# A change to a kernel

A Trainium2 kernel in raw Bass. Each change is traced through the code before it is run; then its result is given, and at the end why.

## The inputs

From the reference program:

~~~python
D_MODEL = 1024
BATCH = 1
SEQ = 1024
DEPTH = 2
CHUNK = 64
Q_BLOCK = 128
HEAD_DIM = 64
ROT_DIM = HEAD_DIM // 4
ROPE_THETA = 500000.0
EPS = 1e-6
N_FOX_HEADS = 8
N_DSA_HEADS = 8
N_IDX_HEADS = 8
IDX_DIM = 64
TOPK_MAX = 256
FOX_W = N_FOX_HEADS * HEAD_DIM
DSA_W = N_DSA_HEADS * HEAD_DIM
EVEN_SIZES = (FOX_W, FOX_W, FOX_W, N_FOX_HEADS,
              DSA_W, HEAD_DIM, HEAD_DIM,
              N_IDX_HEADS * IDX_DIM, IDX_DIM, N_IDX_HEADS)
EVEN_IN = FOX_W * 3 + N_FOX_HEADS + DSA_W + 2 * HEAD_DIM + N_IDX_HEADS * IDX_DIM + IDX_DIM + N_IDX_HEADS
EVEN_MIX = FOX_W + DSA_W
N_SWA_HEADS = 16
N_SWA_KV = 2
WINDOW = 128
WINDOW_CHUNKS = WINDOW // CHUNK
ODD_SIZES = (N_SWA_HEADS * HEAD_DIM, N_SWA_KV * HEAD_DIM, N_SWA_KV * HEAD_DIM)
ODD_IN = N_SWA_HEADS * HEAD_DIM + 2 * N_SWA_KV * HEAD_DIM
ODD_MIX = N_SWA_HEADS * HEAD_DIM
D_FF = 2816
CONV_W = 3
N_EVEN = (DEPTH + 1) // 2
N_ODD = DEPTH // 2
kernel_name = 'hybrid_fox_dsa_swa_convffn'
F32 = jnp.float32
def setup_inputs(seed: int = 0) -> dict:
    key = jax.random.key(seed)
    ks = jax.random.split(key, 16)
    n = jax.random.normal
    x = n(ks[0], (BATCH, SEQ, D_MODEL), F32)
    positions = (jax.random.randint(ks[1], (BATCH, 1), 0, 4096)
                 + jnp.arange(SEQ)[None, :]).astype(jnp.int32)
    norm_gains = 1.0 + 0.05 * n(ks[2], (DEPTH, 4, D_MODEL), F32)
    even_w_in = n(ks[3], (N_EVEN, D_MODEL, EVEN_IN), F32) * D_MODEL ** -0.5
    even_b_forget = 3.0 + 0.5 * n(ks[4], (N_EVEN, N_FOX_HEADS), F32)
    even_w_out = n(ks[5], (N_EVEN, EVEN_MIX, D_MODEL), F32) * EVEN_MIX ** -0.5
    odd_w_qkv = n(ks[6], (N_ODD, D_MODEL, ODD_IN), F32) * D_MODEL ** -0.5
    odd_sinks = 0.5 * n(ks[7], (N_ODD, N_SWA_HEADS), F32)
    odd_w_out = n(ks[8], (N_ODD, ODD_MIX, D_MODEL), F32) * ODD_MIX ** -0.5
    ffn_w_in = n(ks[9], (DEPTH, D_MODEL, 2 * D_FF), F32) * D_MODEL ** -0.5
    ffn_conv_w = n(ks[10], (DEPTH, CONV_W, 2 * D_FF), F32) * CONV_W ** -0.5
    ffn_conv_b = 0.01 * n(ks[11], (DEPTH, 2 * D_FF), F32)
    ffn_w_out = n(ks[12], (DEPTH, D_FF, D_MODEL), F32) * D_FF ** -0.5
    return {'x': x, 'positions': positions, 'norm_gains': norm_gains,
            'even_w_in': even_w_in, 'even_b_forget': even_b_forget, 'even_w_out': even_w_out,
            'odd_w_qkv': odd_w_qkv, 'odd_sinks': odd_sinks, 'odd_w_out': odd_w_out,
            'ffn_w_in': ffn_w_in, 'ffn_conv_w': ffn_conv_w, 'ffn_conv_b': ffn_conv_b,
            'ffn_w_out': ffn_w_out}
def setup_inputs(seed=0):
    import zlib
    import numpy as np
    out = dict(_drawn_inputs(seed))
    spreads = {}
    factors = {'odd_sinks': 8.0, 'ffn_conv_b': 4.343}
    for name, (base, spread) in spreads.items():
        noise = np.random.default_rng([zlib.crc32(name.encode()), seed]).standard_normal(out[name].shape)
        drawn = base * np.exp(spread * noise) if base else spread * noise
        out[name] = __import__('jax').numpy.asarray(drawn.astype(out[name].dtype))
    for name, factor in factors.items():
        out[name] = (out[name] * factor).astype(out[name].dtype)
    return out
~~~

## The kernel

This version passes the check below. Parts that the changes do not touch are left out, as marked.

~~~python
from contextlib import ExitStack
from itertools import accumulate
import numpy as np
import concourse.bass as bass
from concourse import mybir
F32 = mybir.dt.float32
F32R = mybir.dt.float32r
BF16 = mybir.dt.bfloat16
I32 = mybir.dt.int32
U32 = mybir.dt.uint32
ALU = mybir.AluOpType
ACT = mybir.ActivationFunctionType
AX = mybir.AxisListType
P = 128
T = 1024
D = 1024
KT = D // P
TB = T // P
HALF = 512
HD = 64
CHUNK = 64
# ... lines 22 to 25 left out
NH = 8
# ... lines 27 to 32 left out
C_OQ, C_OK, C_OV = 0, 1024, 1152
K_ID, K_TRI, K_SWA, K_DSA1, K_CHUNK = 0, 128, 256, 512, 640
K_FREQ, K_EPS, K_ONE, K_NROW, K_BIT, K_END = 768, 769, 770, 771, 780, 812
def constants():
# ... lines 37 to 42 left out
    kk = np.arange(2 * P)[None, :] // CHUNK - 2
# ... lines 44 to 56 left out
class Stage:
    used = []
    def __init__(self, nc, name):
        self.nc, self.name, self.ctx = nc, name, ExitStack()
# ... lines 61 to 66 left out
    def ps(self, name, shape):
        return self.ctx.enter_context(self.nc.psum_tensor(f"{self.name}_{name}", shape, F32))
    def sem(self, name):
        Stage.used.append(self.nc.alloc_semaphore(f"{self.name}_{name}"))
        return Stage.used[-1]
# ... lines 72 to 76 left out
class Halves:
    def __init__(self, hi, lo):
        self.hi, self.lo = hi, lo
# ... lines 80 to 104 left out
def in_order(text):
    return [(w.rstrip("0123456789"), int(w[len(w.rstrip("0123456789")):])) for w in text.split()]
# ... lines 107 to 113 left out
class FrontWeights:
# ... lines 115 to 117 left out
    EARLY = 2
    def __init__(self, st, w):
        self.raw = [st.sb(f"raw{s}", [P, KT, P], side="right") for s in range(2)]
        self.w_hi, self.w_lo = st.sb("w_hi", [P, 4, KT, P], F32R, side="right"), st.sb("w_lo", [P, 4, KT, P], F32R, side="right")
        self.prod = [st.ps(f"prod{s}", [P, T]) for s in range(2)]
        self.w_in = [st.sem(f"w_in{s}") for s in range(2)]
        self.hi_done, self.lo_done, self.prod_done = st.sem("hi_done"), st.sem("lo_done"), st.sem("prod_done")
        self.turns_in = st.sem("turns_in")
        self.w = w.rearrange("(k p) c -> p k c", p=P)
# ... lines 127 to 146 left out
    def lo(self, pool, n):
        pool.wait_ge(self.hi_done, n + 1)
        for k in range(0, KT, 2):
            lo = pool.tensor_tensor(self.w_lo[:, n % 4, k:k + 2], self.raw[n % 2][:, k:k + 2], self.w_hi[:, n % 4, k:k + 2].bitcast(F32), ALU.subtract)
# ... lines 151 to 156 left out
def setup_stage(nc, block, g, x, positions, norm_gains, conv_w, conv_b, b_forget, consts, gain, act, fw):
    with Stage(nc, "setup") as st:
# ... lines 159 to 162 left out
        rows = st.sb("rows", [88, 4, P])
# ... lines 164 to 167 left out
        ps = [st.ps(f"ps{i}", [P, KT, P]) for i in range(2)]
# ... lines 169 to 260 left out
        def _(dve):
            steps = [0]
# ... lines 263 to 321 left out
def even_front_stage(nc, block, g, fw, act, fqk, dq, fv, kk, dv, iw, isc, packs, select, rounds, pre, heads):
    N_KEY, N_MISC, N_IQ, N_FQK, N_DQ, N_FV = fw.N_KEY, fw.N_MISC, fw.N_IQ, fw.N_FQK, fw.N_DQ, fw.N_FV
    ROPED = [N_KEY] + [N_IQ + i for i in range(4)] + [N_DQ + i for i in range(4)]
    BLOCKS = range(2, TB)
    NB = len(BLOCKS)
    steps = [(h, b) for h in range(NH) for b in BLOCKS]
# ... lines 328 to 344 left out
    with Stage(nc, "front") as st:
# ... lines 346 to 356 left out
        H = [slice(h * HALF, (h + 1) * HALF) for h in range(2)]
# ... lines 358 to 492 left out
        def _(pool):
# ... lines 494 to 536 left out
            for c in range(0, T, T // 4):
                w = slice(c, c + T // 4)
                lo = pool.tensor_tensor(pre.k_lo[1][own, w], heads[1][2][own, w], pre.k_hi[1][own, w].bitcast(F32), ALU.subtract)
# ... lines 540 to 703 left out
    pre.hi_done, pre.lo_done, pre.bias_in, pre.fv_done, pre.fv_taken = pre_hi, pre_lo, pre_bias, fv_done, fv_taken
FIRST_ROPED = 13
SIGNS_BY_TILE = (0, 2, 4, 6, 8, 10, 12, 14, 16, 18, 20)
EARLY_ROUNDS = 26
KB = 1024
class OddFront:
    N_KEY, N_Q, N_V, N_ALL = 0, 1, 9, 10
    ROPED = list(range(9))
    COLUMN = [C_OK] + [C_OQ + P * i for i in range(8)] + [C_OV]
    PAIRS, ROWS = 4, 8
# ... lines 714 to 718 left out
    EARLY = 2
    def __init__(self, nc, g, st, base, act, new_act, w, sinks, early, w_mix, mix_rows, x_src, x_mid, gains, ps, stats, x_in, x_out, gain_in,
                 sq1, iv1, sq2, iv2, mixed, summed, h_ready):
        self.nc, self.g, self.act, self.new_act = nc, g, act, new_act
        self.w, self.sinks, self.w_mix, self.mix_rows = w, sinks, w_mix, mix_rows
        self.x_src, self.x_mid, self.gains, self.ps = x_src, x_mid, gains, ps
# ... lines 725 to 727 left out
        def at(nm, shape, dt, offset):
            return nc.alloc_sbuf_tensor_at(f"odd_{nm}", shape, dt, offset=offset)
        K = base
        self.mhi = [at(f"mhi{k}", [P, D], F32R, K + 4 * KB * k) for k in range(KT)]
        self.mraw = [at(f"mraw{k}", [P, D], F32, K + 32 * KB + 4 * KB * k) for k in range(KT)]
        self.mlo = [at(f"mlo{k}", [P, D], F32R, K + 32 * KB + 4 * KB * k) for k in range(KT)]
        W = K + 64 * KB
        self.raw = [at(f"raw{i}", [P, KT, P], F32, W + 4 * KB * (2 + i)) for i in range(2)]
# ... lines 736 to 758 left out
        rows = [self.ROWS, self.PAIRS]
# ... lines 760 to 769 left out
        self.w_in, self.sink_in = [st.sem(f"w_in{s}") for s in range(2)], st.sem("sink_in")
# ... lines 771 to 780 left out
        self.o_turned, self.o_hi_done, self.o_lo_done = st.sem("o_turned"), st.sem("o_hi_done"), st.sem("o_lo_done")
# ... lines 782 to 794 left out
    def where(self, n):
# ... lines 796 to 821 left out
    def sync(self, sp, load_up):
# ... lines 823 to 849 left out
        rows = self.x_src.rearrange("(b p) d -> b p d", p=P)
# ... lines 851 to 979 left out
    def gpsimd(self, pool):
# ... lines 981 to 988 left out
        for k in range(1, KT, 2):
            pool.wait_ge(self.m_hi, k + 1)
            for c in range(0, D, D // 4):
                w = slice(c, c + D // 4)
                lo = pool.tensor_tensor(self.mlo[k][:, w], self.mraw[k][:, w], self.mhi[k][:, w].bitcast(F32), ALU.subtract)
# ... lines 994 to 1013 left out
    def tensor(self, pe):
        N_KEY, N_V, N_Q, N_ALL, NG = self.N_KEY, self.N_V, self.N_Q, self.N_ALL, self.NG
        act, ident = self.act, self.g.const[:, K_ID:K_ID + P]
        H = [slice(h * HALF, (h + 1) * HALF) for h in range(2)]
# ... lines 1018 to 1256 left out
class Selection:
    ROUNDS = 31
    ORDER = (7, 2, 6, 3, 5, 4)
    BLOCKS = range(2, TB)
    BY_SIGN = (7, 6, 5)
    BY_COUNT = (4, 2, 3)
    def __init__(self, st, g, isc):
        nb = TB - 2
        self.g, self.isc, self.nb, self.n = g, isc, nb, 0
        self.rank = self.eq = None
        self.junk = [st.sb(f"junk{i}", [P, w], BF16, side="right") for i, w in enumerate((T, WIDTH[4]))]
        self.cnt, self.need, self.sgn, self.ok = (st.sb(x, [P, nb], side="right") for x in ("cnt", "need", "sgn", "ok"))
        self.need_early, self.minus = (st.sb(x, [P, nb], side="right") for x in ("need_early", "minus"))
        self.cand, self.upd = (st.sb(x, [P, nb], U32, side="right") for x in ("cand", "upd"))
        self.done, self.minus_ready, self.signed = st.sem("select_step"), st.sem("minus_ready"), st.sem("signed")
# ... lines 1272 to 1427 left out
class EarlyHeads:
    def __init__(self, nc, k_at, q_at, bias_at):
        def at(nm, shape, dt, offset):
            return nc.alloc_sbuf_tensor_at(f"pre_{nm}", shape, dt, offset=offset)
        self.k_hi = [at(f"k_hi{i}", [P, T], F32R, k_at + 4 * KB * i) for i in range(2)]
        self.k_lo = [at(f"k_lo{i}", [P, T], F32R, k_at + 4 * KB * (2 + i)) for i in range(2)]
        self.q = [at(f"q{i}", [P, T], F32R, q_at + 4 * KB * i) for i in range(2)]
        self.negc = [at(f"negc{i}", [P, T], F32, bias_at + 4 * KB * i) for i in range(2)]
# ... lines 1436 to 1442 stand in the diff
    last = [j - 1 for j in first[1:]] + [NPARTS - 1]
    RING, TURNS, AHEAD, EXP_AHEAD, NP, ROWS, GRP = 4, 2, 6, 4, 6, 8, 4
    BEHIND, PT = 2, 4
    HEADS = len(heads)
    FOX_PARTS = first[TB * NH]
    KEYS_AFTER = 4
    fox = lambda n: steps[n]["h"] < NH
    by_dve = [not fox(n) and c > 0 for n, c, e in parts]
    dve_upto = [sum(by_dve[:j + 1]) for j in range(NPARTS)]
    with Stage(nc, "mix") as st:
# ... lines 1453 to 1461 left out
        assert nc.sbuf_base <= pre.bias_at
        k_lo.append(nc.alloc_sbuf_tensor_at("mix_k_lo2", [P, T], F32R, offset=spare[0]))
        select.rank, select.eq = (nc.alloc_sbuf_tensor_at(f"mix_{x}", [P, T], F32, offset=at) for x, at in zip(("rank", "eq"), spare[1:]))
        S_ready, S_taken, exp_done, T_ready = (st.sem(x) for x in ("S_ready", "S_taken", "exp_done", "T_ready"))
        copied_act, copied_dve, summed, rs_ready, O_taken = (st.sem(x) for x in ("copied_act", "copied_dve", "summed", "rs_ready", "O_taken"))
        hi_packed, lo_packed, key_hi, key_lo, k_hi_packed, k_lo_packed = (
# ... lines 1468 to 1473 stand in the diff
        work = [0] + list(accumulate(select.chore_work(i, rounds) for i in range(chores)))
        due = [sum(w * spare_time[-1] < work[-1] * t for w in work[:-1]) for t in spare_time]
# ... lines 1476 to 1483 left out
        def pack_head_hi(act, h, what):
            x, r, k = heads[h]
            own, other = halves(r)
            if what == "own":
                act.wait_ge(S_ready, last[TB * (h - 1) - 1] + 1)
                act.activation(k_hi[h % 2][own, :], k[own, :], ACT.Copy).then_inc(k_hi_packed, 1)
            elif what == "other":
                act.activation(k_hi[h % 2][other, :], k[own, :], ACT.Copy).then_inc(k_hi_packed, 1)
# ... lines 1492 to 1494 left out
        def pack_sparse_keys(act, r):
            act.activation(k_hi[2][HD * r:HD * r + HD, :], dsa_keys, ACT.Copy).then_inc(key_hi, 1)
        def pack_head_lo(engine, h):
# ... lines 1498 to 1500 left out
            if h < NH:
                engine.wait_ge(k_hi_packed, 2 * (h - 2) + 1)
                own, other = halves(r)
                for i, to in enumerate((own, other)):
                    for c in range(0, T, T // 4):
                        w = slice(c, c + T // 4)
                        lo = engine.tensor_tensor(k_lo[h % 2][to, w], k[own, w], k_hi[h % 2][own, w].bitcast(F32), ALU.subtract)
# ... lines 1508 to 1528 left out
        def _(sp):
            sp.wait_ge(pre.fv_done, TB)
            for h in range(1, NH):
# ... lines 1532 to 1537 stand in the diff
            pool.wait_ge(pre.lo_done, 5)
            pool.wait_ge(first_other, 1)
            for c in range(0, T, T // 4):
                w = slice(c, c + T // 4)
                lo = pool.tensor_tensor(k_lo[1][other, w], heads[1][2][own, w], k_hi[1][own, w].bitcast(F32), ALU.subtract)
            lo.then_inc(first_other, 1)
            for h in range(2, HEADS):
                pack_head_lo(pool, h)
                if h == KEYS_AFTER:
                    pool.wait_ge(key_hi, 2)
                    for r in range(2):
                        pool.tensor_tensor(k_lo[2][HD * r:HD * r + HD, :], dsa_keys, k_hi[2][HD:P, :].bitcast(F32), ALU.subtract).then_inc(key_lo, 1)
            pool.wait_ge(lo_packed, HEADS - 2)
        @block.tensor
        def _(pe):
            def scores(j):
                n, c, e = parts[j]
                h, b, ks = steps[n]["h"], steps[n]["b"], key_slot(steps[n]["h"])
                if j == first[TB * h] and h < 2:
                    pe.wait_ge(pre.hi_done, h + 6)
                    pe.wait_ge(pre.lo_done, h + 4)
# ... lines 1559 to 1564 left out
                if j >= RING:
                    pe.wait_ge(S_taken, j - RING + 1)
# ... lines 1567 to 1591 left out
            pe.wait_ge(pre.fv_taken, TB)
# ... lines 1593 to 1599 left out
            pe.wait_ge(S_taken, NPARTS)
# ... lines 1601 to 1605 left out
        def _(act):
            def exp(n):
                nk = steps[n]["nk"]
                act.wait_ge(S_taken, last[n] + 1)
                act.activation(prob[:, n % NP, 0:nk], prob[:, n % NP, 0:nk], ACT.Exp,
                               bias=low[:, n % ROWS, last[n] - first[n]:last[n] - first[n] + 1], scale=-1.0).then_inc(exp_done, 1)
            def copy(j):
# ... lines 1613 to 1616 left out
                act.activation(pT[:, j % PT, 0:e - c], TR[j % TURNS][:, 0:e - c], ACT.Copy).then_inc(copied_act, 1)
            done = 0
            for j in range(NPARTS):
# ... lines 1620 to 1625 stand in the diff
                        pack_sparse_keys(act, h)
                    else:
                        pack_head_hi(act, h, what)
# ... lines 1629 to 1634 left out
        def _(dve):
            def bias_max(j):
# ... lines 1637 to 1641 left out
                if fox(n) and n % TB == 0 and n:
                    dve.wait_ge(negc_in[steps[n]["h"] % 2], 16 * ((steps[n]["h"] + 1) // 2))
                if i:
                    dve.wait_ge(S_taken, j)
                elif TB * NH + 2 <= n < TB * NH + TB:
                    select.settle(dve)
                dve.tensor_tensor_reduce(prob[:, n % NP, c:e], S[j % RING][:, 0:e - c], bias(n, c, e), -0.125,
                                         low[:, n % ROWS, i - 1:i] if i else BIG, ALU.add, ALU.min,
                                         low[:, n % ROWS, i:i + 1]).then_inc(S_taken, 1)
# ... lines 1651 to 1656 left out
            def normalise(grp):
# ... lines 1658 to 1661 left out
                dve.reciprocal(inv, sums[:, :, HD:HD + 1]).then_inc(rs_ready, 1)
                dve.wait_ge(rs_ready, grp + 1)
                dve.tensor_tensor(x["o"][:, x["b"]:x["b"] + GRP, x["col"]:x["col"] + HD], sums[:, :, 0:HD],
                                  inv.to_broadcast([P, GRP, HD]), ALU.mult).then_inc(O_taken, 1)
            dve.wait_ge(pre.bias_in, 16)
            groups = chore = 0
# ... lines 1668 to 1673 stand in the diff
                if 0 <= j - AHEAD < NPARTS and by_dve[j - AHEAD]:
                    copy(j - AHEAD)
                while groups < N // GRP and last[groups * GRP + GRP - 1] + AHEAD + BEHIND <= j:
# ... lines 1677 to 1688 stand in the diff
    NP = 7 * NS
    A11, S2, S1, S3, A12, S4, A22 = range(7)
    DT = FT // 2
# ... lines 1692 to 1700 stand in the diff
        t = nc.alloc_sbuf_tensor_at(f"{name}_{nm}", shape, dt, offset=offset)
        size = int(np.prod(shape[1:])) * (2 if dt == BF16 else 4)
        ends[0] = max(ends[0], offset + size)
        return t
    if odd_mixer:
        G, SMALL, RING, Y, RAW = base, base + 90 * KB, base + 90 * KB + 512, base + 114 * KB + 512, base + 122 * KB + 512
        odd_input, act = act, act_halves(nc, "odd_act", base + 130 * KB + 512)
    else:
        RING, RAW, Y, G = base, base + 24 * KB, base + 32 * KB, base + 40 * KB
        SMALL = base + 128 * KB
# ... lines 1711 to 1724 left out
    w_slots = [G + 56 * KB, G + 60 * KB] + [RING + 8 * KB * (c % 3) + 4 * KB * i for c in range(NT_UP - 3, NT_UP) for i in range(2)]
    NW, NB = len(w_slots), 8
    s_hi = [at(f"s_hi{i}", [P, QUARTER, P], F32R, a) for i, a in enumerate(w_slots)]
    s_lo = [at(f"s_lo{i}", [P, QUARTER, P], F32R, a + 2 * KB) for i, a in enumerate(w_slots)]
    w_sum = [at(f"w_sum{i}", [P, QUARTER, P], F32, G + 64 * KB + 2 * KB * i) for i in range(2)]
    up = {x: at(f"up_{x}", [P, T], F32, G + 68 * KB + 4 * KB * i) for i, x in enumerate("gv")}
    merged = at("merged", [P, HALF], F32, G + 76 * KB)
# ... lines 1732 to 1739 stand in the diff
            self.x = [at(f"x{i}{nm}", [P, D], F32, ring + 4 * KB * i) for i in range(2)]
            self.junk = at(f"junk{nm}", [P, D], BF16, ring + 8 * KB)
            self.h = [at(f"h{i}{nm}", [P, D], F32, th + 4 * KB * i) for i in range(2)]
    R = HALF_OF
    n_mid = Norm("m", G + 64 * KB, G + 72 * KB, Y)
    n_out = Norm("o", G + 22 * KB, G + 30 * KB, RAW)
    last_x = None if onward else at("x_last", [P, D], F32, RING + 4 * KB)
# ... lines 1747 to 1754 left out
    NR = 4
    raw_ring = [at(f"draw{i}", [P, HALF], F32, RAW + 2 * KB * i) for i in range(NR)]
    a11, a21, a22, a12 = quarters = [at(f"a{x}", [P, DT, HALF], F32, G + 22 * KB * i) for i, x in enumerate(("11", "21", "22", "12"))]
    s4_lo, s4_hi = (at(f"s4_{x}", [P, DT, HALF], F32R, G + a * KB) for a, x in ((0, "lo"), (44, "hi")))
    wt = at("wt", [P, DT, HALF], F32, R)
    c2 = at("c2", [P, TB // 2, D], F32, R + 32 * KB)
    c11 = at("c11", [P, TB // 2, HALF], F32, Y)
    raw_up = [at(f"raw{i}", [P, KT, P], F32, RAW + 4 * KB * i) for i in range(2)]
    raw_pair[1] = dict(zip("gv", raw_up))
# ... lines 1764 to 1770 stand in the diff
    wo = w_out[layer]
    off = {"g": 0, "v": FT}
    tapw = lambda x, t, i: g.conv[:, (layer * 3 + t) * 2 * FT + off[x] + i:(layer * 3 + t) * 2 * FT + off[x] + i + 1]
    biasw = lambda x, i: g.conv[:, 6 * 2 * FT + layer * 2 * FT + off[x] + i:6 * 2 * FT + layer * 2 * FT + off[x] + i + 1]
    rows_of = lambda t: t.rearrange("(b p) d -> b p d", p=P)
    ident = g.const[:, K_ID:K_ID + P]
    with Stage(nc, name) as st:
        st.sb("arena", [P, (194 * KB + 512 if odd_mixer else 129 * KB) // 4])
        raw_in = [st.sem(f"raw_in{i}") for i in range(2 if odd_mixer else 4)]
        gain_in = [st.sem(f"gain_in{i}") for i in range(2)]
        x_in, x_out = [st.sem(f"x_in{i}") for i in range(2)], [st.sem(f"x_out{i}") for i in range(2)]
        if not odd_mixer:
            mhi_done, mlo_done, rt1, rt2 = st.sem("mhi_done"), st.sem("mlo_done"), st.sem("rt1"), st.sem("rt2")
            o_turned, o_hi, o_lo = st.sem("o_turned"), st.sem("o_hi"), st.sem("o_lo")
# ... lines 1785 to 1801 left out
        row_in, wt_in = [st.sem(f"row_in{i}") for i in range(NR)], [st.sem(f"wt_in{i}") for i in range(4)]
# ... lines 1803 to 1807 left out
        tail_in, tail_out = (None, None) if onward else (st.sem("tail_in"), st.sem("tail_out"))
        out_sq1, out_rt1, out_iv1, out_mixed, out_summed = (st.sem(f"out_{x}") for x in ("sq1", "rt1", "iv1", "mixed", "summed"))
        out_gained = st.sem("out_gained")
        out_sq2, out_rt2, out_iv2, out_h, out_turned, out_hi, out_lo = (st.sem(f"out_{x}") for x in ("sq2", "rt2", "iv2", "h", "turned", "hi", "lo"))
# ... lines 1812 to 1818 stand in the diff
        MIXES = 0 if odd else TB
        if ahead:
            next_in, next_hi, next_lo = [st.sem(f"next_in{i}") for i in range(2)], st.sem("next_hi"), st.sem("next_lo")
            next_raw = [at(f"next_raw{i}", [P, KT, P], F32, unit(2 + i)) for i in range(2)]
            next_w = [[at(f"next_{part}{i}", [P, KT, P], F32R, unit(u + j)) for i, u in enumerate((0, 4))] for j, part in enumerate(("hi", "lo"))]
# ... lines 1824 to 1848 left out
        def wait_row(eng, q):
            eng.wait_ge(row_in[q % NR], 16 * (q // NR + 1))
# ... lines 1851 to 1853 left out
        def wait_quarter(eng, i):
            sems, u = (gated_in, NEAR.index(i)) if i < 2 * DT else (far_in, i - 2 * DT)
# ... lines 1856 to 1864 left out
        for q in range(-1, steps_of(P3)):
            early = {P7: "t3", P6: "t2", P4: "t4", P5: "t1"}.get((q + 1) // DT)
# ... lines 1867 to 1887 left out
        def weight_of(r, q):
            raw = raw_pair[raw_set(r)]
            return {A11: raw["g"][:, 0:QUARTER, :], A12: raw["g"][:, QUARTER:KT, :], S4: raw["g"][:, QUARTER:KT, :],
                    S3: raw["v"][:, 0:QUARTER, :], A22: raw["v"][:, QUARTER:KT, :], S1: w_sum[0][:], S2: w_sum[1][:]}[q]
        with nc.Block() as block:
            @block.sync
            def _(sp):
# ... lines 1895 to 1898 left out
                def load_x(n):
# ... lines 1900 to 1905 left out
                    src = rows_of(x_src if n < TB else x_mid)[n % TB]
                    sp.dma_start((n_mid if n < TB else n_out).x[n % 2][:], src).then_inc(x_in[n % 2], 16)
                def load_up(u):
                    if u >= 2:
                        sp.wait_ge(up_lo, u - 1)
# ... lines 1911 to 1917 stand in the diff
                    if r >= 2:
                        sp.wait_ge(s_lo_done, 7 * (r - 1))
                    elif raw_set(r) == 0:
                        wait_act(sp)
                    for j, x in enumerate("gv"):
# ... lines 1923 to 1929 left out
                def load_row(q):
# ... lines 1931 to 1937 left out
                    sp.dma_start(raw_ring[q % NR][:], wo[r * P:(r + 1) * P, c]).then_inc(row_in[q % NR], 16)
                def load_wt(j):
# ... lines 1940 to 1943 left out
                    sp.dma_start(wt[:, j, :], wo[(DT + j) * P:(DT + j + 1) * P, H[1]]).then_inc(wt_in[j % 4], 16)
                def load_quarter(i):
# ... lines 1946 to 1956 left out
                    sems, u = (gated_in, NEAR.index(i)) if x < 2 else (far_in, i - 2 * DT)
                    if u >= 4:
# ... lines 1959 to 1970 stand in the diff
                    load_gains(0, n_mid, gains[0], gains[1])
                    load_up(0)
# ... lines 1973 to 2025 left out
                if not onward:
                    sp.wait_ge(step_done, steps_of(P3))
                    sp.dma_start(last_x[:], rows_of(x_mid)[TB - 1]).then_inc(tail_in, 16)
# ... lines 2029 to 2035 left out
            def _(sc):
                def first(n, src):
# ... lines 2038 to 2040 left out
                    sc.activation(std1[:, n:n + 1], ss1[:, n:n + 1], ACT.Sqrt, bias=g.const[:, K_EPS:K_EPS + 1],
                                  scale=1.0 / D).then_inc(rt1, 1)
                def store_x(n):
                    sc.wait_ge(summed, n + 1)
                    sc.dma_start(rows_of(x_mid)[n], n_mid.x[n % 2][:]).then_inc(x_out[n % 2], 16)
                def second(n):
# ... lines 2047 to 2049 left out
                    sc.activation(std2[:, n:n + 1], ss2[:, n:n + 1], ACT.Sqrt, bias=g.const[:, K_EPS:K_EPS + 1],
                                  scale=1.0 / D).then_inc(rt2, 1)
                def split_h(n, src):
# ... lines 2053 to 2059 stand in the diff
                def step_hi(q):
                    p, j = divmod(q, DT)
                    if p < P3:
# ... lines 2063 to 2075 left out
                        sc.activation(a_slot(q)[0], a_source(q), ACT.Copy).then_inc(a_hi, 1)
# ... lines 2077 to 2090 left out
                    sc.activation(b_slot(q)[0], b_source(q), ACT.Copy).then_inc(b_hi, 1)
                    if p in (P5, P2) and (q - steps_of(P5)) % 2 == 0:
# ... lines 2093 to 2095 left out
                        sc.activation(s4_hi[:, n, :], a11[:, n, :], ACT.Copy).then_inc(s4_hi_done, 1)
                def keep(p, b):
                    sc.wait_ge(step_done, steps_of(p + 1))
                    dst, kept = {P1: (c11[:, b, :], p1_kept), P7: (c2[:, b, H[1]], p7_kept), P6: (c2[:, b, H[0]], u2_kept)}[p]
                    sc.activation(dst, out_bank(p, b), ACT.Copy).then_inc(kept, 1)
                def part_square(b):
                    sc.wait_ge(o11_done, b + 1)
                    sc.activation(n_out.junk[:, H[0]], c11[:, b, :], ACT.Square, accum_out=ss1[:, b:b + 1]).then_inc(part_sq, 1)
                    sc.wait_ge(part_sq, b + 1)
                def out_first(b):
# ... lines 2106 to 2116 left out
                    sc.activation(n_out.junk[:] if b < TB // 2 else n_out.junk[:, H[0]], src, ACT.Square, accum_out=ss1[:, n:n + 1]).then_inc(out_sq1, 1)
                    sc.wait_ge(out_sq1, b + 1)
                    sc.activation(std1[:, n:n + 1], ss1[:, n:n + 1], ACT.Sqrt, bias=shift, scale=1.0 / D).then_inc(out_rt1, 1)
                def out_second(b):
                    n = TB + b
                    if b == TB - 1 and not onward:
                        for i, h in enumerate(H):
                            sc.wait_ge(out_summed, TB + i)
                            sc.dma_start(rows_of(x_dst)[b][:, h], last_x[:, h]).then_inc(tail_out, 16)
                        return
                    sc.wait_ge(out_summed, b + 1)
                    sc.dma_start(rows_of(x_dst)[b], n_out.x[n % 2][:]).then_inc(x_out[n % 2], 16)
# ... lines 2129 to 2132 left out
                    sc.activation(std2[:, n:n + 1], ss2[:, n:n + 1], ACT.Sqrt, bias=g.const[:, K_EPS:K_EPS + 1],
                                  scale=1.0 / D).then_inc(out_rt2, 1)
                def out_split(b):
                    if not onward:
                        return
                    for i in range(2 * b, 2 * b + 2):
                        sc.wait_ge(out_turned, i + 1)
                        k = 4 * (i % 2)
                        sc.activation(act.block(act.hi, b)[:, k:k + 4, :], turn_bank(i).rearrange("p (k c) -> p k c", k=4), ACT.Copy).then_inc(out_hi, 1)
                def mix_and_norms():
                    for what, i in FIRST_STEPS:
                        if what == "heads":
# ... lines 2145 to 2152 stand in the diff
                        if b in (2, 3):
                            split_h(b - 2, ps[2 + b % 2])
                        first(b, ps[b % 2])
                        if b >= 3:
                            split_h(b - 1, ps[2 + (b - 1) % 2])
# ... lines 2158 to 2178 left out
                def token_sums_hi(k):
                    for j, i in enumerate((1, 3, 2)):
                        sc.wait_ge(t_sum, 4 * k + j + 1)
                        sc.activation(t_hi[i][:, k, :], t_raw[i][:, k, :], ACT.Copy).then_inc(t_hi_done, 1)
                def hi(m):
# ... lines 2184 to 2193 left out
                    sc.activation(s_hi[m % NW][:], weight_of(r, q), ACT.Copy).then_inc(s_hi_done, 1)
                def first_product(r):
# ... lines 2196 to 2198 left out
                    sc.activation(up["g"][:, H[0]], bank(7 * r + A11), ACT.Copy).then_inc(first_done, 1)
# ... lines 2200 to 2224 left out
                sc.activation(t_hi[4], t4_sum[:], ACT.Copy).then_inc(t4_hi_done, 1)
# ... lines 2226 to 2253 left out
                for what, b in LAST_STEPS:
# ... lines 2255 to 2264 left out
                    elif what == "next" and ahead:
                        sc.wait_ge(next_in[b], 16)
                        sc.wait_ge(step_done, steps_of(P3) + WHOLE)
                        sc.activation(next_w[0][b][:], next_raw[b][:], ACT.Copy).then_inc(next_hi, 1)
# ... lines 2269 to 2273 left out
            def _(pool):
# ... lines 2275 to 2306 left out
                for i in range(2 if ahead else 0):
                    pool.wait_ge(next_hi, i + 1)
                    for k in range(0, KT, 2):
                        lo = pool.tensor_tensor(next_w[1][i][:, k:k + 2], next_raw[i][:, k:k + 2], next_w[0][i][:, k:k + 2].bitcast(F32), ALU.subtract)
                    lo.then_inc(next_lo, 1)
            @block.tensor
            def _(pe):
# ... lines 2314 to 2395 left out
                def turn_heads(b):
                    if b >= 2:
                        pe.wait_ge(o_lo, b - 1)
                    for k in range(HALF // P if b < 2 else 0, KT):
                        part, c = heads[k * P // HALF], k * P % HALF
                        mm = pe.transpose(heads_bank(b)[:, k, :], part[:, b, c:c + P], ident)
# ... lines 2402 to 2421 stand in the diff
                        pe.wait_ge(o_lo, b + 1)
                        pe.wait_ge(mixed, b - 1)
                        mix_block(b, range(KT)).then_inc(mix_ready, 1)
                        if b == 2:
                            pe.wait_ge(o_lo, TB)
                            turn(0, ps[2])
# ... lines 2428 to 2494 left out
            def _(dve):
# ... lines 2496 to 2559 left out
                def weight_sums(r):
                    if r >= NS:
                        return
                    raw = raw_pair[raw_set(r)]
# ... lines 2564 to 2643 left out
                def out21(b):
                    dve.wait_ge(u2_kept, b + 1)
                    dve.wait_ge(step_done, steps_of(P4 + 1))
                    dve.tensor_tensor(c2[:, b, H[0]], c2[:, b, H[0]], out_bank(P4, b), ALU.add).then_inc(o21_done, 1)
                def out22(b):
                    dve.wait_ge(p7_kept, b + 1)
                    dve.wait_ge(step_done, steps_of(P5 + 1))
                    dve.tensor_tensor(c2[:, b, H[1]], c2[:, b, H[1]], out_bank(P5, b), ALU.add).then_inc(o22_done, 1)
                def part_bias():
                    dve.wait_ge(part_sq, TB // 2)
                    dve.tensor_scalar(std1[:, 0:TB // 2], ss1[:, 0:TB // 2], 1.0 / D, EPS, ALU.mult, ALU.add).then_inc(part_ready, 1)
# ... lines 2655 to 2659 left out
                def out_mix(b):
                    n, later = TB + b, b - TB // 2
                    if b == 0:
                        dve.wait_ge(gain_in[1], 32 if onward else 16)
# ... lines 2664 to 2672 left out
                    dve.tensor_tensor(out_h_of(b)[:, H[0]], c11[:, later, :], n_out.g1[:, H[0]], ALU.mult).then_inc(out_gained, 1)
                    dve.wait_ge(out_sq1, b + 1)
                    dve.tensor_tensor(out_h_of(b)[:, H[1]], out_bank(P3, later), n_out.g1[:, H[1]], ALU.mult).then_inc(out_mixed, 1)
# ... lines 2676 to 2711 left out
                def mix_and_norms():
                    for what, i in FIRST_STEPS:
                        if what == "heads":
# ... lines 2715 to 2724 stand in the diff
                        mix(b, ps[b % 2])
                        add(b)
                        if b >= 3:
                            split_h(b - 1, ps[2 + (b - 1) % 2])
                        scale(b)
                    split_h(TB - 1, ps[2 + (TB - 1) % 2])
                def lo_part(u):
                    dve.wait_ge(whi_done, u + 1)
                    dve.tensor_tensor(wlo[u % 3][:], raw_up[u % 2][:], whi[u % 3][:].bitcast(F32), ALU.subtract).then_inc(up_lo, 1)
# ... lines 2734 to 2799 left out
def build(nc, x, positions, norm_gains, even_w_in, even_b_forget, even_w_out, odd_w_qkv, odd_sinks, odd_w_out,
# ... lines 2801 to 2805 left out
    with Stage(nc, "main") as st:
# ... lines 2807 to 2814 left out
        x_mid = nc.dram_tensor("x_mid", [T, D], F32).ap()
        x_odd = nc.dram_tensor("x_odd", [T, D], F32).ap()
# ... lines 2817 to 2819 left out
            return Halves(*([scope.sb(f"{p}{h}", [P, KT, HALF], F32R, side=side) for h in range(2)] for p in ("hi", "lo")))
        o = Stage(nc, "o")
        bias = Stage(nc, "sel")
        isc = bias.sb("isc", [P, PACK[-1] + WIDTH[-1]], side="right")
        select = Selection(bias, g, isc)
# ... lines 2825 to 2830 stand in the diff
            setup_stage(nc, block, g, x, positions, norm_gains, ffn_conv_w, ffn_conv_b, even_b_forget, consts, row(0, 0), act, fw)
            with Stage(nc, "even") as ev:
                fv_at = -(-nc.sbuf_base // 32) * 32
                fv = ev.sb("fv", [P, TB, NH, VW])
                fqk_at = -(-nc.sbuf_base // 32) * 32
                fqk = ev.sb("fqk", [P, 8, T])
                dq = ev.sb("dq", [P, 4, T])
                kk = ev.sb("kk", [P, T])
# ... lines 2839 to 2843 left out
                early = EARLY_ROUNDS
                heads = [(fqk[:, h // 2, :], h % 2, fqk[:, 4 + h // 2, :]) for h in range(NH)]
                heads += [(dq[:, h // 2, :], h % 2, None) for h in range(NH)]
                pre = EarlyHeads(nc, act_at + 48 * KB, act_at - 8 * KB, act_at + 16 * KB)
# ... lines 2848 to 2851 left out
                ps = [trunk_ps.ps(f"ps{i}", [P, T]) for i in range(4)]
                o_dsa, o_fox = (o.sb(x, [P, TB, D // 2], side="right") for x in ("o_dsa", "o_fox"))
                dsa_bias = lambda b: (const[:, K_CHUNK:K_CHUNK + P] if b == 0 else const[:, K_DSA1:K_DSA1 + 2 * P] if b == 1
                                      else isc[:, packed(b)])
                steps = [dict(h=h, b=b, nk=(b + 1) * P, col=h * HD, o=o_fox, v=lambda kt, h=h: fv[:, kt, h, :])
# ... lines 2857 to 2863 stand in the diff
            o.__exit__(None, None, None)
# ... lines 2865 to 2871 stand in the diff
        trunk_ps.__exit__(None, None, None)
_INS = ['x', 'positions', 'norm_gains', 'even_w_in', 'even_b_forget', 'even_w_out', 'odd_w_qkv', 'odd_sinks',
# ... lines 2874 to 2884 left out
~~~

## The check

Each version is built for the chip and then run in the instruction-level simulator with its race detector on. The run must end, and the outputs must be finite and agree with the reference within bounds. A version can fail by a data race, a semaphore race, a deadlock, NaN or inf, wrong values, a read of memory that it has not written, or a refusal by the build. The simulator fills memory that was never written with NaN and refuses most reads of bytes that still belong to an earlier tile.

## Change 1, to the kernel above

~~~diff
--- before.py
+++ after.py
@@ -1436,7 +1436,20 @@
         self.mask_id, self.mask = (at(x, [P, P], F32R, bias_at + 8 * KB + 4 * P * i) for i, x in enumerate(("mask_id", "mask")))
         self.q_at, self.q_end = q_at, q_at + 8 * KB
         self.bias_at = bias_at
-def causal_stage(nc, block, g, ps, heads, dsa_keys, spare, steps, select, rounds, pre):
+class MixRows:
+    EARLY = 3
+    HI_SLOT = (3, 4, 5, 0, 2, 10, 14, 12)
+    LO_SLOT = (6, 7, 8, 1, 9, 11, 15, 13)
+    HI_AFTER_TURN = {5: 3, 6: 3, 7: 7}
+    LO_AFTER_TURN = {4: 1, 5: 5, 6: 5, 7: 8}
+    def __init__(self, nc, where, w_mix):
+        def at(nm, dt, slot):
+            return nc.alloc_sbuf_tensor_at(f"mixrow_{nm}", [P, D], dt, offset=where + 4 * KB * slot)
+        self.where, self.w = where, w_mix
+        self.hi = [at(f"hi{k}", F32R, a) for k, a in enumerate(self.HI_SLOT)]
+        self.lo = [at(f"lo{k}", F32R, a) for k, a in enumerate(self.LO_SLOT)]
+        self.raw = [at(f"raw{k}", F32, a) for k, a in enumerate(self.LO_SLOT[:self.EARLY])]
+def causal_stage(nc, block, g, ps, heads, dsa_keys, spare, steps, select, rounds, pre, rows):
     parts = [(n, c, min(x["nk"], c + HALF)) for n, x in enumerate(steps) for c in range(0, x["nk"], HALF)]
     N, NPARTS = len(steps), len(parts)
     first = [next(j for j, p in enumerate(parts) if p[0] == n) for n in range(N)]
@@ -1468,6 +1481,9 @@
             st.sem(x) for x in ("hi_packed", "lo_packed", "key_hi", "key_lo", "k_hi_packed", "k_lo_packed"))
         negc_in = [st.sem(f"negc_in{s}") for s in range(2)]
         first_other = st.sem("first_other")
+        row_in, row_hi, row_lo = (st.sem(x) for x in ("row_in", "row_hi", "row_lo"))
+        ROW_HI_AT = {NPARTS - 26 + 4 * k: k for k in range(rows.EARLY)}
+        ROW_LO_AT = {NPARTS - 14 + 4 * k: k for k in range(rows.EARLY)}
         chores = select.late_chores(rounds)
         CHORE_PARTS = first[TB * NH + TB - 1]
         spare_time = list(accumulate(4 * (e - c) + 20 if j >= AHEAD + BEHIND else 0 for j, (n, c, e) in enumerate(parts[:CHORE_PARTS])))
@@ -1532,6 +1548,9 @@
                 if h >= 2:
                     sp.wait_ge(S_taken, last[TB * (h - 1) - 1] + 1)
                 sp.dma_start(negc[h % 2][:], g.negc_dram[h:h + 1, :].partition_broadcast(P)).then_inc(negc_in[h % 2], 16)
+            sp.wait_ge(S_taken, FOX_PARTS)
+            for k in range(rows.EARLY):
+                sp.dma_start(rows.raw[k][:], rows.w[k * P:(k + 1) * P, :]).then_inc(row_in, 16)
         @block.gpsimd
         def _(pool):
             own, other = halves(1)
@@ -1620,6 +1639,9 @@
                 if j == 2:
                     own, other = halves(1)
                     act.activation(k_hi[1][other, :], heads[1][2][own, :], ACT.Copy).then_inc(first_other, 1)
+                if j in ROW_HI_AT:
+                    act.wait_ge(row_in, 16 * rows.EARLY)
+                    act.activation(rows.hi[ROW_HI_AT[j]][:], rows.raw[ROW_HI_AT[j]][:], ACT.Copy).then_inc(row_hi, 1)
                 if j in packing:
                     h, what = packing[j]
                     if what == "sparse":
@@ -1668,6 +1690,10 @@
             for j in range(NPARTS + AHEAD + BEHIND + 1):
                 if j < NPARTS:
                     bias_max(j)
+                if j in ROW_LO_AT:
+                    k = ROW_LO_AT[j]
+                    dve.wait_ge(row_hi, k + 1)
+                    dve.tensor_tensor(rows.lo[k][:], rows.raw[k][:], rows.hi[k][:].bitcast(F32), ALU.subtract).then_inc(row_lo, 1)
                 while j < CHORE_PARTS and chore < due[j]:
                     select.late_chore(dve, chore, rounds)
                     chore += 1
@@ -1677,12 +1703,13 @@
                     normalise(groups)
                     groups += 1
             dve.wait_ge(O_taken, N // GRP)
+            dve.wait_ge(row_lo, rows.EARLY)
 def act_halves(nc, name, offset):
     act = Halves(*([nc.alloc_sbuf_tensor_at(f"{name}_{p}{h}", [P, KT, HALF], F32R, offset=offset + 32 * KB * h + 16 * KB * i)
                     for h in range(2)] for i, p in enumerate(("hi", "lo"))))
     act.offset = offset
     return act
-def trunk_stage(nc, g, name, layer, act, w_mix, mix_rows, w_in, w_out, gains, x_src, x_mid, x_dst, onward, ps, odd_mixer=None, ahead=None, heads=None):
+def trunk_stage(nc, g, name, layer, act, w_mix, mix_rows, w_in, w_out, gains, x_src, x_mid, x_dst, onward, ps, odd_mixer=None, ahead=None, heads=None, rows=None):
     PLAIN = 3
     NT_UP = 2 * PLAIN
     NS = FT - PLAIN
@@ -1692,9 +1719,8 @@
     NQ = 7 * DT
     P1, P7, P6, P4, P5, P2, P3 = range(7)
     WHOLE = 5
-    MIX_PIECES = len(mix_rows(0))
-    MIX_ROWS = P // MIX_PIECES
-    MIX_LOADS = 0 if odd_mixer else 2 * MIX_PIECES
+    EARLY = rows.EARLY if rows else 0
+    MIX_LOADS = (0, 0) if odd_mixer else tuple(len(range(EARLY + i, KT, 4)) for i in range(2))
     base = -(-nc.sbuf_base // 32) * 32
     ends = [base]
     def at(nm, shape, dt, offset):
@@ -1732,8 +1758,7 @@
     gate_out = at("gate_out", [P, T], F32, G + 78 * KB)
     ss1, std1, inv1, ss2, std2, inv2 = (at(n, [P, 2 * TB], F32, SMALL + 64 * i)
                                         for i, n in enumerate(("ss1", "std1", "inv1", "ss2", "std2", "inv2")))
-    mhi = at("mhi", [P, KT, D], F32R, G)
-    mlo = at("mlo", [P, KT, D], F32R, G + 32 * KB)
+    assert rows is None or rows.where == G
     class Norm:
         def __init__(self, nm, rows, ring, th):
             self.g1, self.g2 = at(f"g1{nm}", [P, D], F32, rows), at(f"g2{nm}", [P, D], F32, rows + 4 * KB)
@@ -1764,7 +1789,7 @@
     raw_set = lambda r: (NS - 1 - r) % 2
     raw_far = [at(f"rawm{i}", [P, KT, P], F32, Y + 4 * KB * i) for i in range(2)]
     def raw_mix(k):
-        return raw_up[k] if k < 2 else raw_far[k - 2] if k < 4 else raw_mix(k - 4)
+        return (raw_up + raw_far)[(k - EARLY) % 4]
     flat = lambda t: t[:].rearrange("p k c -> p (k c)")
     H = [slice(h * HALF, (h + 1) * HALF) for h in range(2)]
     wi = w_in[layer].rearrange("(k p) c -> p k c", p=P)
@@ -1812,7 +1837,8 @@
         odd = odd_mixer and OddFront(nc, g, st, base, odd_input, act, *odd_mixer, w_mix, mix_rows, x_src, x_mid, gains, ps,
                                      ([ss1, ss2], [std1, std2], [inv1, inv2]), x_in, x_out, gain_in[0],
                                      sq1, iv1, sq2, iv2, mixed, summed, h_ready)
-        FIRST_STEPS = in_order("heads0 heads1 mix0 mix1 heads2 heads3 mix2 heads4 heads5 mix3 heads6 heads7 mix4 mix5 mix6 mix7")
+        FIRST_STEPS = in_order("heads0 heads1 heads2 mix3 heads3 heads4 mix4 heads5 mix5 heads6 mix6 heads7 mix7")
+        MIX_AFTER = (2, 3, 4, 6)
         heads_bank = lambda b: ps[2 + b % 2].rearrange("p (k c) -> p k c", k=KT)
         last_in = lambda n, ring: n + (NP - 1 - n) // ring * ring
         slot_free = lambda u: last_in(2 + u, NW) + 1
@@ -1911,7 +1937,7 @@
                     elif odd:
                         sp.wait_ge(odd.O_taken, odd.NG)
                     else:
-                        sp.wait_ge(mlo_done, 5 + u)
+                        sp.wait_ge(mlo_done, (KT - EARLY, 2)[u])
                     i, x = u // 2, "gv"[u % 2]
                     sp.dma_start(raw_up[u % 2][:], wi[:, :, (off[x] + i) * P:(off[x] + i + 1) * P]).then_inc(raw_in[u % 2], 16)
                 def load_pair(r):
@@ -1959,12 +1985,12 @@
                         sp.wait_ge(sems[u % 4], 16 * (u // 4))
                     sp.dma_start(quarters[x][:, j, :], gated_dram[f, :, H[h]]).then_inc(sems[u % 4], 16)
                 def mix_loads():
-                    for k in range(KT):
-                        if k >= 4:
-                            sp.wait_ge(mlo_done, k - 3)
-                        for i, r in enumerate(mix_rows(k)):
-                            sp.dma_start(flat(raw_mix(k))[MIX_ROWS * i:MIX_ROWS * (i + 1), :], w_mix[r:r + MIX_ROWS, :]).then_inc(raw_in[k % 4], 16)
-                        if k == 5:
+                    for k in range(EARLY, KT):
+                        m = k - EARLY
+                        if m >= 4:
+                            sp.wait_ge(mlo_done, m - 3)
+                        sp.dma_start(flat(raw_mix(k)), rows.w[k * P:(k + 1) * P, :]).then_inc(raw_in[m % 4], 16)
+                        if m == 3:
                             load_x(0)
                             load_x(1)
                     sp.wait_ge(o_turned, TB)
@@ -2053,7 +2079,7 @@
                     sc.wait_ge(turned, n + 1)
                     sc.activation(act.block(act.hi, n), src[:].rearrange("p (k c) -> p k c", k=KT), ACT.Copy).then_inc(hi_done, 1)
                 def split_w(s):
-                    sc.wait_ge(raw_in[s % 2], 16 * (MIX_LOADS + s // 2 + 1))
+                    sc.wait_ge(raw_in[s % 2], 16 * (MIX_LOADS[s % 2] + s // 2 + 1))
                     if s >= 3:
                         sc.wait_ge(tile_done, s - 2)
                     sc.activation(whi[s % 3][:], raw_up[s % 2][:], ACT.Copy).then_inc(whi_done, 1)
@@ -2145,8 +2171,10 @@
                             sc.wait_ge(o_turned, i + 1)
                             sc.activation(act.block(act.hi, i), heads_bank(i), ACT.Copy).then_inc(o_hi, 1)
                         else:
-                            sc.wait_ge(raw_in[i % 4], 16 * MIX_PIECES * (i // 4 + 1))
-                            sc.activation(mhi[:, i, :], flat(raw_mix(i)), ACT.Copy).then_inc(mhi_done, 1)
+                            sc.wait_ge(raw_in[(i - EARLY) % 4], 16 * ((i - EARLY) // 4 + 1))
+                            if i in rows.HI_AFTER_TURN:
+                                sc.wait_ge(o_turned, rows.HI_AFTER_TURN[i])
+                            sc.activation(rows.hi[i][:], flat(raw_mix(i)), ACT.Copy).then_inc(mhi_done, 1)
                     for b in range(TB):
                         if b < 3:
                             split_w(b)
@@ -2402,20 +2430,18 @@
                     mm.then_inc(o_turned, 1)
                 def mix_block(b, ks):
                     for k in ks:
-                        if b == 0:
-                            pe.wait_ge(mlo_done, k + 1)
+                        if b == 0 and k >= EARLY:
+                            pe.wait_ge(mlo_done, k - EARLY + 1)
                         mm = three_passes(pe, [ps[b % 2][:, h] for h in H], act.block(act.hi, b)[:, k, :], act.block(act.lo, b)[:, k, :],
-                                          [mhi[:, k, h] for h in H], [mlo[:, k, h] for h in H], k == 0, k == KT - 1)
+                                          [rows.hi[k][:, h] for h in H], [rows.lo[k][:, h] for h in H], k == 0, k == KT - 1)
                     return mm
                 def mix_blocks():
                     for b in range(TB):
                         turn_heads(b)
-                        if b in (3, 5, 7):
+                        if b in MIX_AFTER:
                             for two in range(2):
                                 pe.wait_ge(o_lo, two + 1)
-                                mix_block(two, [b // 2 - 1])
-                    for two in range(2):
-                        mix_block(two, [3])
+                                mix_block(two, [MIX_AFTER.index(b)])
                     for two in range(2):
                         mix_block(two, range(4, KT)).then_inc(mix_ready, 1)
                     for b in range(2, TB):
@@ -2715,10 +2741,10 @@
                             dve.wait_ge(o_hi, i + 1)
                             dve.tensor_tensor(act.block(act.lo, i), heads_bank(i), act.block(act.hi, i).bitcast(F32), ALU.subtract).then_inc(o_lo, 1)
                         else:
-                            dve.wait_ge(mhi_done, i + 1)
-                            if i:
-                                dve.wait_ge(o_turned, min(TB, 2 * i))
-                            dve.tensor_tensor(mlo[:, i, :], flat(raw_mix(i)), mhi[:, i, :].bitcast(F32), ALU.subtract).then_inc(mlo_done, 1)
+                            dve.wait_ge(mhi_done, i - EARLY + 1)
+                            if i in rows.LO_AFTER_TURN:
+                                dve.wait_ge(o_turned, rows.LO_AFTER_TURN[i])
+                            dve.tensor_tensor(rows.lo[i][:], flat(raw_mix(i)), rows.hi[i][:].bitcast(F32), ALU.subtract).then_inc(mlo_done, 1)
                     for b in range(TB):
                         if b in (2, 3):
                             split_h(b - 2, ps[2 + b % 2])
@@ -2825,6 +2851,7 @@
         eh = Stage(nc, "e_h")
         act = halves_of(eh, "right")
         act_at = nc.sbuf_top
+        rows = MixRows(nc, -(-nc.sbuf_base // 32) * 32 + (64 + 40) * KB, even_w_out[0])
         wring = Stage(nc, "wring")
         fw = FrontWeights(wring, even_w_in[0])
         with nc.Block() as block:
@@ -2857,7 +2884,7 @@
                          for h in range(NH) for b in range(TB)]
                 steps += [dict(h=NH + h, b=b, nk=(b + 1) * P, col=h * HD, o=o_dsa, v=lambda kt: dv[:, kt, :], bias=dsa_bias(b))
                           for h in range(NH) for b in range(TB)]
-                causal_stage(nc, block, g, ps, heads, kk[HD:P, :], [fqk_at + 4 * KB * i for i in (1, 0, 4)], steps, select, select.ROUNDS - early, pre)
+                causal_stage(nc, block, g, ps, heads, kk[HD:P, :], [fqk_at + 4 * KB * i for i in (1, 0, 4)], steps, select, select.ROUNDS - early, pre, rows)
         with Stage(nc, "rest") as rs:
             act = act_halves(nc, "rest", -(-nc.sbuf_base // 32) * 32)
             rs.sb("act", [P, 16 * KT * P])
@@ -2865,7 +2892,7 @@
             bias.__exit__(None, None, None)
             Stage.recycle(nc)
             early = trunk_stage(nc, g, "l0", 0, act, even_w_out[0], lambda k: [P * k], ffn_w_in, ffn_w_out, (row(0, 1), row(0, 2), row(0, 3), row(1, 0)),
-                        x[0], x_mid, x_odd, True, ps, ahead=(odd_w_qkv[0], OddFront.COLUMN), heads=(o_fox, o_dsa))
+                        x[0], x_mid, x_odd, True, ps, ahead=(odd_w_qkv[0], OddFront.COLUMN), heads=(o_fox, o_dsa), rows=rows)
             Stage.recycle(nc)
         trunk_stage(nc, g, "l1", 1, act, odd_w_out[0], lambda k: [HD * (4 * (k // 2) + k % 2), HD * (4 * (k // 2) + 2 + k % 2)], ffn_w_in, ffn_w_out, (row(1, 1), row(1, 2), row(1, 3), None),
                         x_odd, x_mid, out[0], False, ps, odd_mixer=(odd_w_qkv[0], odd_sinks, early))
~~~

### Trace

1. Hunks in order.
   - `MixRows`: 16 slots of 4 KB from `where`; `causal_stage` gains `rows`.
   - Causal semaphores `row_in`, `row_hi`, `row_lo`; tables `ROW_HI_AT`, `ROW_LO_AT`.
   - SP loads raw rows 0-2; ACT rounds them to hi; DVE forms lo; DVE tail wait.
   - Trunk signature, `MIX_LOADS` pair, `mhi`/`mlo` removed, assert added, `raw_mix` rotated by EARLY.
   - `FIRST_STEPS`, `MIX_AFTER`; `load_up`, `mix_loads`, `split_w` counts; ACT and DVE mix steps with turn waits; PE `mix_block`/`mix_blocks`.
   - `build` creates `rows` and passes it to both stages.

2. Addresses. Let B0 be the aligned left base. `where` = B0+104 KB. In the trunk `rs.sb("act", [P, 16*KT*P])` takes 64 KB, and G = base+40 KB, so G = B0+104 KB if the left side is otherwise unchanged. `assert rows is None or rows.where == G` holds with `ev`, `setup` and `mix` closed and `o`, `sel`, `e_h` and `wring` allocating on the right.

3. Slot tables. HI (3,4,5,0,2,10,14,12) and LO (6,7,8,1,9,11,15,13) cover 0 to 15 once each. `raw[k]` shares LO slots 6, 7, 8. DVE then subtracts in place, element for element at the same address, so aliasing raw with lo costs nothing.

4. Can the row loads hit live attention memory? Slots 3-8 are B0+116 to B0+140 KB. The right side holds `isc` 4224 words (six packed widths, 16,896 bytes), junk 2,048+1,280, and small tiles, about 20 KB. Call S the start of the 32 KB holding `o_fox` and `o_dsa`, relative to `where`. With `e_h` freed first (left out), S = act_at+32 KB, so act_at is at S-32.

5. S can be bounded by other printed lines. The l1 arena is 194 KB+512 from B0, so top-B0 is at least 194.5 KB; S = top-B0-20-136 gives at least 38.5 KB. Above, `load_x(0)` fills `n_mid.x` at G+72 KB ahead of `sp.wait_ge(o_turned, TB)` in the old code too, so o should end by G+72, S at most 40. The left-out body of `load_x` could weaken this upper bound.

6. With S between 38.5 and 40, `pre.q` lies at about -1.5..+8 KB, `negc` from about +22.5, masks up to +33 KB. Slots 3-8 (+12..+36) overlap `negc` and masks. Does anything still read them? `sp.wait_ge(S_taken, FOX_PARTS)` precedes the loads. Parts per head: four blocks of one part, four of two, so 12; FOX_PARTS = 96. Each S_taken comes from DVE after its `tensor_tensor_reduce` read the bias and after PE finished that score. Sparse heads use `dsa_bias`, from const or isc. Fox readers are therefore finished. `k_hi`/`k_lo` at act_at+48 are above +54 and untouched.

7. Mix-stage left tiles: the printed assertion is `nc.sbuf_base <= pre.bias_at`, about +22.5, which alone does not exclude +12..+22. Printed even tiles add to about 69 KB before dv and iw; prob adds 24 KB, pT 8 KB, a third k_hi 4 KB: about 107 KB of the 116. The remaining allocations are left out, so this sum stays open and no collision is shown.

8. Causal loop. NPARTS = 192. ACT converts at j=166, 170, 174; DVE subtracts at 178, 182, 186. `act.wait_ge(row_in, 48)` demands all three 16s, so DMA order does not matter. DVE at 178 has finished `bias_max(178)`; it needs ACT through iteration 166, which needs earlier S_taken values and PE work on earlier parts. At 186 it needs iteration 174. No cycle appears. The final `row_lo` wait is 3, one per subtract.

9. Block exit separates these writes from trunk PE reads of rows 0-2, where `if b == 0 and k >= EARLY` drops the wait. row_hi is awaited by DVE and row_lo at the tail, so both producers have completed.

10. Trunk loads. EARLY=3: m=0..4 for k=3..7. `raw_mix`: k=3 raw_up0, 4 raw_up1, 5 raw_far0, 6 raw_far1, 7 raw_up0. Semaphores m%4: raw_in[0] receives two, the others one. The m=4 load waits `mlo_done` 1, the release of raw_up0. MIX_LOADS = (len{3,7}, len{4}) = (2,1), agreeing with `split_w`: s=0 waits 48, s=1 waits 32. `load_up(0)` waits 5, `load_up(1)` waits 2: the last users are the fifth and second.

11. Does moving `load_x` to m==3 remove a needed wait? Formerly k=4 and k=5 waited mlo_done 1 and 2 ahead of it, whose `o_turned` guard was 2. That never protected the end of `o_dsa`; by step 5 the ring is clear of o.

12. Turn guards, with o_fox block b at S+2b and o_dsa block b at S+16+2b (o_dsa allocated first, so higher). Taking S=38.5: slot 9 (36-40) touches fox block 0, guard 1. Slot 10 (40-44) reaches block 2, guard 3. Slot 11 reaches 4, guard 5. Slot 12 reaches 6, guard 7. Slot 13 (52-56) holds fox 6, 7 and dsa 0, guard 8. Slot 14 (56-60) holds dsa 0-2, guard 3. Slot 15 reaches dsa 4, guard 5. At S=40 slot 9 is empty and slot 14 starts exactly at dsa 0. The guards fit throughout the interval; slots 0-2 and 3-8 lie below S.

13. `o_turned` n means block n-1's last transpose completed; PE matmuls complete in program order, by the Trainium skill's TensorE page. For blocks 0 and 1 `turn_heads` starts at k=4; their fox half is turned elsewhere, in left-out code.

14. PE order: turns 0,1,2, then k=0; turn 3, k=1; turn 4, k=2; turn 5; turn 6, k=3 (mlo_done 1); turn 7; k=4..7 (2..5). ACT/DVE do mix3 after heads2, so mlo_done 1 precedes the PE wait. mix4 follows heads4, mix5 heads5, mix6 heads6; mix7 waits 7 and 8 after heads7, which PE issues before k=4. Turn 7 needs o_lo 6, supplied by heads5. No cycle.

15. PSUM: mix partials use ps[0], ps[1]; turns use ps[2], ps[3], different banks. k==0 starts and k==7 stops each group, and no other group opens there between. Y: `n_mid.h` overlaps raw_far, but its writers follow mix7 and mix_ready, after mlo_done 5.

16. l1: rows is None, EARLY 0, MIX_LOADS (0,0); `odd` takes its own mix tensors. fp32 sources, F32R outputs and engines match existing splits, all in SBUF.

17. Weighing: no fault follows from the printed lines. The riskiest access is writing hi/lo rows over head outputs in slots 9-15; `HI_AFTER_TURN`/`LO_AFTER_TURN` close it given the S bounds. The open doubt is the unprinted left extent beneath slot 3. A pass is forecast.

Verdict before the run: it passes the check (chance of passing: 79 in 100).

### Result

The version passed the check. It also gave the right result on a Trainium2 chip.

## Why change 1 passed

A near version deadlocked:

~~~text
DeadlockException: Deadlock detected!
simulate(): machine quiescent with 15 timeline(s) still parked — deadlock:
  Core 0: DVE waits for ACT, ACT waits for DVE.
  Core 0: DVE is stuck at I-7619 (TensorTensor, kernel.py:1696): mix_row_hi (Sem179) is 0 and must be >= 1. ACT I-6653 (Activation, kernel.py:1644) would add 1, but comes 1 instruction after I-6651, where ACT is stuck; 2 more instructions would add to it.
  Core 0: ACT is stuck at I-6651 (Activation, kernel.py:1629): mix_S_taken (Sem161) is 169 and must be >= 170. DVE I-26719 (ISA, kernel.py:1670) would add 1, but comes 3 instructions after I-7619, where DVE is stuck; 22 more instruc
~~~

From that version to this one:

~~~diff
--- before.py
+++ after.py
@@ -1484,5 +1484,5 @@
         row_in, row_hi, row_lo = (st.sem(x) for x in ("row_in", "row_hi", "row_lo"))
         ROW_HI_AT = {NPARTS - 26 + 4 * k: k for k in range(rows.EARLY)}
-        ROW_LO_AT = {NPARTS - 24 + 4 * k: k for k in range(rows.EARLY)}
+        ROW_LO_AT = {NPARTS - 14 + 4 * k: k for k in range(rows.EARLY)}
         chores = select.late_chores(rounds)
         CHORE_PARTS = first[TB * NH + TB - 1]
~~~

The tightest place is the handshake between two in-order loops in the mix stage. DVE at `j in ROW_LO_AT` waits for `row_hi`, which ACT raises at `j in ROW_HI_AT`. ACT also waits for `S_taken`, which DVE raises once per `bias_max`.

With NPARTS = 192, ACT converts at 166, 170 and 174. ACT runs `exp` ahead of its own index: `EXP_AHEAD` is 4, and the calling loop is left out. `act.wait_ge(S_taken, last[n] + 1)` can therefore ask for more than 166.

In the near version the subtracts sat at 168, 172 and 176. DVE had done `bias_max(168)`, so `mix_S_taken` was 169, and it waited for `mix_row_hi` 1. ACT, one instruction before that conversion, was stuck needing 170. Each waited for the other.

`ROW_LO_AT = {NPARTS - 14 + 4 * k ...}` moves the subtracts to 178, 182 and 186. At the first, DVE has finished `bias_max(178)`, so its in-order queue has issued 179 increments; the 170 that blocked ACT no longer depends on the waiting subtract. Both tables step by 4, so DVE stays 12 indices past each conversion. The rule, that a wait must not precede on its queue what the other engine needs first, comes from the code and the message.

The trace in hindsight. The forecast was right. Step 8 decided it: it printed the right indices, 166/170/174 against 178/182/186, and found no cycle. Yet "which needs earlier S_taken values" leaves out the number that matters: the near run's ACT, before its first conversion, needed 170, above the index of that conversion, 166. The margin from `EXP_AHEAD` was not worked out, and step 17 named the head-output slots as riskiest, which the near run does not test.

One false number, step 7: "about 107 KB"; its own terms, 69 + 24 + 8 + 4, give 105. Steps 4 to 7 and 12 rest partly on left-out allocations and on bounds for S. The pass settles for the simulator the doubt under slot 3, and the correct chip result agrees.

To carry over. When a wait on another engine is inserted into one of two software-pipelined loops, compute how far ahead of its own index the other loop's earlier waits reach, and check that the inserted wait sits after the increments they need.
